# A change to a kernel

A Trainium2 kernel in Tile for eight cores. Each change is traced through the code before it is run; then its result is given, and at the end why.

## The inputs

From the reference program:

~~~python
D_MODEL = 2048
BATCH = 1
SEQ = 512
DEPTH = 1
CHUNK = 64
Q_BLOCK = 128
HEAD_DIM = 128
N_HEADS_DIFF = D_MODEL // 256
DIFF_QK_DIM = HEAD_DIM // 2
N_HEADS_FOX = D_MODEL // 256
WIDTH_DIFF = N_HEADS_DIFF * HEAD_DIM
WIDTH_FOX = N_HEADS_FOX * HEAD_DIM
D_IN_PROJ = 3 * WIDTH_DIFF + 3 * WIDTH_FOX + N_HEADS_FOX
D_FF = 4 * D_MODEL
EPS = 1e-6
OFF_QA = WIDTH_DIFF
OFF_KA = 2 * WIDTH_DIFF
OFF_VA = 3 * WIDTH_DIFF
OFF_QB = 3 * WIDTH_DIFF + WIDTH_FOX
OFF_KB = 3 * WIDTH_DIFF + 2 * WIDTH_FOX
OFF_VB = 3 * WIDTH_DIFF + 3 * WIDTH_FOX
kernel_name = "hybrid_diff_fox_gated_block"
_drawn_inputs = setup_float32
def setup_float32(seed: int = 0) -> dict:
    key = jax.random.key(0)
    ks = jax.random.split(key, 24)
    f32 = jnp.float32
    def dense(k, fan_in, fan_out):
        return jax.random.normal(k, (DEPTH, fan_in, fan_out), f32) * fan_in ** -0.5
    def gain(k, n):
        return 1.0 + 0.05 * jax.random.normal(k, (DEPTH, n), f32)
    def small(k, n, scale=0.01):
        return scale * jax.random.normal(k, (DEPTH, n), f32)
    return {
        "x": jax.random.normal(ks[0], (BATCH, SEQ, D_MODEL), f32),
        "norm_mix": gain(ks[1], D_MODEL),
        "w_in": dense(ks[2], D_MODEL, D_IN_PROJ),
        "b_forget": 2.0 + 0.5 * jax.random.normal(ks[3], (DEPTH, N_HEADS_FOX), f32),
        "qnorm_diff": gain(ks[4], DIFF_QK_DIM),
        "knorm_diff": gain(ks[5], DIFF_QK_DIM),
        "lambda_q1": small(ks[6], DIFF_QK_DIM, 0.1),
        "lambda_k1": small(ks[7], DIFF_QK_DIM, 0.1),
        "lambda_q2": small(ks[8], DIFF_QK_DIM, 0.1),
        "lambda_k2": small(ks[9], DIFF_QK_DIM, 0.1),
        "subln_diff": gain(ks[10], HEAD_DIM),
        "qnorm_fox": gain(ks[11], HEAD_DIM),
        "knorm_fox": gain(ks[12], HEAD_DIM),
        "w_branch_diff": dense(ks[13], WIDTH_DIFF, D_MODEL),
        "w_branch_fox": dense(ks[14], WIDTH_FOX, D_MODEL),
        "w_gate": dense(ks[15], D_MODEL, 2 * D_MODEL),
        "b_gate": small(ks[16], 2 * D_MODEL),
        "w_out": dense(ks[17], D_MODEL, D_MODEL),
        "norm_mlp": gain(ks[18], D_MODEL),
        "w_mlp_up": dense(ks[19], D_MODEL, D_FF),
        "w_mlp_down": dense(ks[20], D_FF, D_MODEL),
    }
def setup_float32(seed=0):
    import zlib
    import numpy as np
    out = dict(_drawn_inputs(seed))
    spreads = {}
    factors = {'qnorm_diff': 3.07,
     'lambda_q1': 132.872,
     'lambda_k2': 166.166,
     'qnorm_fox': 6.37,
     'knorm_fox': 7.322,
     'b_gate': 24.169,
     'lambda_k1': 4.879}
    for name, (base, spread) in spreads.items():
        noise = np.random.default_rng([zlib.crc32(name.encode()), seed]).standard_normal(out[name].shape)
        drawn = base * np.exp(spread * noise) if base else spread * noise
        out[name] = __import__('jax').numpy.asarray(drawn.astype(out[name].dtype))
    for name, factor in factors.items():
        out[name] = (out[name] * factor).astype(out[name].dtype)
    return out
def setup_inputs():
    return {k: jnp.asarray(v).astype(jnp.bfloat16) for k, v in setup_float32(0).items()}
~~~

## The kernel

This version passes the check below. Lines that stand in the diff are not repeated here, as marked.

~~~python
import heapq
from concourse import mybir
import concourse.bass as bass
from concourse.masks import make_identity
ALL = [list(range(8))]
BF = mybir.dt.bfloat16
F32 = mybir.dt.float32
ALU = mybir.AluOpType
AF = mybir.ActivationFunctionType
AX = mybir.AxisListType
EPS = 1e-6
NEG = -1.0e30
SYNC = mybir.DependencyInfo(mybir.DependencyClass.Sync, mybir.DependencyReason.DATA)
def input_shard_spec():
    c = ("core_a", "core_b", "hbm")
    return {
        "x": (None, None, c),
        "norm_mix": (None, c),
        "norm_mlp": (None, c),
        "w_branch_diff": (None, None, c),
        "w_branch_fox": (None, None, c),
        "w_out": (None, None, c),
        "w_mlp_up": (None, None, c),
        "w_mlp_down": (None, c, None),
    }
class Pipe:
    def __init__(self):
# ... lines 28 to 35 stand in the diff
            ready, _, gen = heapq.heappop(self.heap)
            self.now = max(self.now, ready)
            r = next(gen, None)
            if r is not None:
                self.now += r[0]
                self.add(gen, r[1])
    def mm(self, cost, fn):
        self.step(self.now)
        fn()
        self.now += cost
def kernel(tc, ins, outs):
    nc = tc.nc
    ET = mybir.EngineType
    with (
        tc.manual_schedule(engines={ET.PE, ET.DVE, ET.Activation, ET.Pool, ET.SP}),
        tc.sbuf_pool(name="big", bufs=1) as big,
        tc.sbuf_pool(name="cst", bufs=1) as cst,
        tc.sbuf_pool(name="wk", bufs=1) as wk,
        tc.psum_pool(name="ps", bufs=1) as ps,
    ):
        emit(tc, nc, ins, outs[0], big, cst, wk, ps)
def emit(tc, nc, ins, out, big, cst, wk, ps):
    V, A, P, T, S = nc.vector, nc.scalar, nc.gpsimd, nc.tensor, nc.sync
    def after(inst, earlier):
        tc.add_manual_dep(inst.ins, earlier.ins.name, SYNC, reason="load order")
    w_d = big.tile([128, 16, 385], BF, name="w_d", offset=0)
    w_f = big.tile([128, 16, 384], BF, name="w_f", offset=12320)
    wg = [big.tile([128, 16, 256], BF, name=f"wg{i}", offset=24608 + 8192 * i) for i in range(2)]
    hT = big.tile([128, 8, 2, 512], BF, name="hT", offset=40992)
    orv = [[big.tile([128, 8, 256], BF, name=f"orv{b}{h}", offset=57376 + 4096 * (2 * b + h)) for h in range(2)] for b in range(2)]
    mrv = [[big.tile([128, 8, 256], BF, name=f"mrv{h}{m}", offset=73760 + 4096 * (2 * h + m)) for m in range(2)] for h in range(2)]
    wb = big.tile([128, 16, 256], BF, name="wb", offset=90144)
    wo = big.tile([128, 16, 256], BF, name="wo", offset=98336)
    wu = big.tile([128, 16, 1024], BF, name="wu", offset=106528)
    def psa(nm):
        return ps.tile([128, 512], F32, name=nm, tag="a", bufs=4)
    def pstr(nm):
        return ps.tile([128, 1024], BF, name=nm, tag="tr", bufs=2)
    def pspv(nm):
        return ps.tile([128, 512], F32, name=nm, tag="pv", bufs=2)
    def gather(cc, sem, dst, src, pat="R p f -> S p R f"):
        inc = cc.remote_dma_broadcast_einops(dst, src, remote_sem=sem, repeat=pat)
        cc.wait_inc(sem, inc, acquire=[dst])
    xn = cst.tile([128, 4, 256], BF, name="xn")
    small = cst.tile([128, 2], BF, name="small")
    xsrc = ins["x"][0].rearrange("(t p) c -> p t c", p=128)
    A.dma_start(out=xn[:, 0:2, :], in_=xsrc[:, 0:2, :])
    A.dma_start(out=small[:], in_=ins["norm_mix"][0].rearrange("(k p) -> p k", p=128))
    A.dma_start(out=xn[:, 2:4, :], in_=xsrc[:, 2:4, :])
    pid = nc.sync.partition_id()
    pidv = nc.vector.partition_id()
    wgsrc = ins["w_gate"][0].rearrange("(k p) c -> p k c", p=128)
    def load_gate(b, k0, k1):
# ... lines 89 to 94 stand in the diff
    c1 = tc.collective(
        replica_groups=ALL,
        shared_outs=[ssr[:], hT[:]] + [o[:] for b in orv for o in b] + [m[:] for h in mrv for m in h],
        sems=13,
    )
    cc = c1.__enter__()
    sems = list(cc.sems)
    ones = cst.tile([128, 128], F32, name="ones")
    P.memset(ones[:], 1.0)
    onesb = cst.tile([128, 128], BF, name="onesb")
    P.memset(onesb[:], 1.0)
    expo = cst.tile([128, 4], F32, name="expo")
    P.memset(expo[:], -0.5)
    E = cst.tile([128, 512], F32, name="E")
    P.iota(E[:], pattern=[[1, 512]], base=-384, channel_multiplier=-1, allow_small_or_imprecise_dtypes=True)
    g1 = cst.tile([128, 2], F32, name="g1")
    V.tensor_copy(out=g1[:], in_=small[:])
    warm = psa("warm")
    def warmup(n):
        for _ in range(n):
            T.matmul(warm[:, 0:128], lhsT=ident[:], rhs=ident[:], start=True, stop=True)
    warmup(12)
    xT = cst.tile([128, 2, 512], BF, name="xT")
# ... lines 118 to 138 stand in the diff
    warmup(16)
    chain = []
    def load(o, i, depth=3):
        d = S.dma_start(out=o, in_=i)
        if len(chain) >= depth:
# ... lines 144 to 180 stand in the diff
        chain.append(d)
    load(wb[:, 0:8, :], ins["w_branch_diff"][0].rearrange("(k p) c -> p k c", p=128))
    load(wb[:, 8:16, :], ins["w_branch_fox"][0].rearrange("(k p) c -> p k c", p=128))
    wosrc = ins["w_out"][0].rearrange("(k p) c -> p k c", p=128)
    for k0 in (0, 8):
        load(wo[:, k0 : k0 + 8, :], wosrc[:, k0 : k0 + 8, :])
    wusrc = ins["w_mlp_up"][0].rearrange("(k p) c -> p k c", p=128)
    def load_up(k0):
        return load(wu[:, k0 : k0 + 2, :], wusrc[:, k0 : k0 + 2, :], depth=2)
    for k0 in range(0, 10, 2):
        load_up(k0)
    M = cst.tile([128, 128], BF, name="M")
    P.memset(M[:], 0.0)
    P.affine_select(out=M[:], in_=M[:], pattern=[[-1, 128]], compare_op=ALU.is_ge, fill=NEG, base=0, channel_multiplier=1)
    U = cst.tile([128, 128], F32, name="U")
    P.memset(U[:], -1.0)
    P.affine_select(out=U[:], in_=U[:], pattern=[[1, 128]], compare_op=ALU.is_ge, fill=0.0, base=0, channel_multiplier=-1)
    sl8 = cst.tile([128, 8], F32, name="sl8")
    for h in range(8):
        P.memset(sl8[:, h : h + 1], 2.0 ** -(h + 1))
    nsl = cst.tile([128, 1], F32, name="nsl")
    V.tensor_copy(out=nsl[:], in_=sl8[:, bass.ds(pidv, 1)])
    A.activation(out=E[:], in_=E[:], func=AF.Abs, scale=nsl[:])
    V.tensor_scalar(out=E[:], in0=E[:], scalar1=-1.0, scalar2=None, op0=ALU.mult)
    V.memset(E[0:64, 448:512], NEG)
    vx = cst.tile([128, 4], F32, name="vx")
    V.tensor_reduce(out=vx[:], in_=ssr[:].rearrange("p r t -> p t r"), axis=AX.X, op=ALU.add)
    V.tensor_scalar(out=vx[:], in0=vx[:], scalar1=1.0 / 2048, scalar2=EPS, op0=ALU.mult, op1=ALU.add)
    r1 = cst.tile([128, 4], F32, name="r1")
    P.tensor_tensor(out=r1[:], in0=vx[:], in1=expo[:], op=ALU.pow)
    evx = cst.tile([128, 4], F32, name="evx")
    V.tensor_scalar(out=evx[:], in0=vx[:], scalar1=EPS, scalar2=None, op0=ALU.mult)
    rhb = cst.tile([128, 4], BF, name="rhb")
    V.tensor_copy(out=rhb[:], in_=r1[:])
    rlo = cst.tile([128, 4], F32, name="rlo")
    V.tensor_tensor(out=rlo[:], in0=r1[:], in1=rhb[:], op=ALU.subtract)
    rd = wk.tile([128, 2, 4, 128], BF, name="rd")
    for j, r in enumerate((rhb, rlo)):
        V.tensor_tensor(out=rd[:, j], in0=ident[:].unsqueeze(1).to_broadcast([128, 4, 128]), in1=r[:].unsqueeze(2).to_broadcast([128, 4, 128]), op=ALU.mult)
    R1 = cst.tile([128, 512], F32, name="R1")
    gz = [cst.tile([128, 2, 2, 256], F32, name=f"gz{m}") for m in range(2)]
    def gate_evac(b, m, pg):
        V.tensor_tensor(out=gz[m][:, :, b, :], in0=pg[:].rearrange("p (h f) -> p h f", h=2), in1=R1[:].rearrange("p (h f) -> p h f", h=2), op=ALU.mult)
    pg = [psa(f"pgd{m}") for m in range(2)]
    for t in range(4):
        for k0, k1 in ((0, 8), (8, 16)) if t == 0 else ((0, 16),):
            for m in range(2):
                for k in range(k0, k1):
                    T.matmul(pg[m][:, t * 128 : (t + 1) * 128], lhsT=wg[0][:, k, m * 128 : (m + 1) * 128], rhs=hT[:, k // 2, k % 2, t * 128 : (t + 1) * 128], start=(k == 0), stop=(k == 15))
    pR = pspv("pR")
    for j in range(2):
        T.matmul(pR[:], lhsT=onesb[:], rhs=rd[:, j].rearrange("p t f -> p (t f)"), start=(j == 0), stop=(j == 1))
    A.copy(out=R1[:], in_=pR[:])
    for m in range(2):
        gate_evac(0, m, pg[m])
    sf = cst.tile([128, 12], F32, name="sf")
    V.tensor_copy(out=sf[:], in_=sm2[:])
    gq = cst.tile([128, 2], F32, name="gq")
    V.tensor_scalar(out=gq[:, 0:1], in0=sf[:, 0:1], scalar1=sf[:, 1:2], scalar2=64.0**-0.5, op0=ALU.mult, op1=ALU.mult)
    V.tensor_scalar(out=gq[:, 1:2], in0=sf[:, 2:3], scalar1=sf[:, 3:4], scalar2=128.0**-0.5, op0=ALU.mult, op1=ALU.mult)
    gsub = cst.tile([128, 1], F32, name="gsub")
    V.tensor_scalar(out=gsub[:], in0=sf[:, 4:5], scalar1=0.8, scalar2=None, op0=ALU.mult)
    hb = cst.tile([128, 4], F32, name="hb")
    V.tensor_scalar(out=hb[:], in0=sf[:, 8:12], scalar1=0.5, scalar2=None, op0=ALU.mult)
    lsum = cst.tile([128, 2], F32, name="lsum")
    ljunk = wk.tile([128, 64], F32, name="ljunk")
    for j in range(2):
        V.tensor_tensor_reduce(out=ljunk[:], in0=lamv[:, 2 * j, :], in1=lamv[:, 2 * j + 1, :], scale=1.0, scalar=0.0, op0=ALU.mult, op1=ALU.add, accum_out=lsum[:, j : j + 1])
    lexp = cst.tile([128, 2], F32, name="lexp")
    A.activation(out=lexp[:], in_=lsum[:], func=AF.Exp)
    neglam = cst.tile([128, 1], F32, name="neglam")
    V.tensor_scalar(out=neglam[:], in0=lexp[:, 1:2], scalar1=lexp[:, 0:1], scalar2=-0.2, op0=ALU.subtract, op1=ALU.add)
    kT = [cst.tile([128, 512], BF, name=f"kT{b}") for b in range(2)]
    vv = [[cst.tile([128, 128], BF, name=f"v{b}{t}") for t in range(4)] for b in range(2)]
    os_ = [[cst.tile([128, 256], BF, name=f"os{b}{h}") for h in range(2)] for b in range(2)]
# ... lines 256 to 262 stand in the diff
    y = cst.tile([128, 4], F32, name="y")
    cb_done = []
    def forget():
        ya = wk.tile([128, 4], F32, name="ya")
        A.activation(out=ya[:], in_=y[:], func=AF.Abs)
        A.activation(out=ya[:], in_=ya[:], func=AF.Exp, scale=-1.0)
        A.activation(out=ya[:], in_=ya[:], func=AF.Ln, bias=1.0)
        lf = wk.tile([128, 4], F32, name="lf")
        V.scalar_tensor_tensor(out=lf[:], in0=y[:], scalar=0.0, in1=ya[:], op0=ALU.min, op1=ALU.subtract)
        nx = wk.tile([128, 4], F32, name="nx")
        V.memset(nx[:, 0:1], 0.0)
        for t in range(1, 4):
            V.tensor_tensor(out=nx[:, t : t + 1], in0=nx[:, t - 1 : t], in1=lf[:, t - 1 : t], op=ALU.subtract)
# ... lines 276 to 287 stand in the diff
        sq = wk.tile([128, 256], F32, name="sq", bufs=2)
        A.activation(out=sq[:], in_=pq[:, 0:256], func=AF.Square, scale=float(w) ** -0.5)
        A.activation(out=vv[b][t][:], in_=pq[:, 256:384], func=AF.Copy, scale=r1[:, t : t + 1])
        if b == 0:
            V.tensor_scalar(out=y[:, t : t + 1], in0=pq[:, 384:385], scalar1=r1[:, t : t + 1], scalar2=sf[:, 5:6], op0=ALU.mult, op1=ALU.add)
        s4 = wk.tile([128, 4], F32, name="s4", bufs=2)
        V.tensor_reduce(out=s4[:, 0:ns], in_=sq[:].rearrange("p (s w) -> p s w", s=ns), axis=AX.X, op=ALU.add)
# ... lines 295 to 312 stand in the diff
            p = wk.tile([128, 2, 512], BF, name="p", bufs=2)
            for i in range(2):
# ... lines 315 to 334 stand in the diff
        pT = wk.tile([128, 512], BF, name="pT", bufs=2)
        if b == 0:
# ... lines 337 to 343 stand in the diff
        on = wk.tile([128, 128], BF, name="on", bufs=2)
        if b == 0:
            o2 = wk.tile([128, 128], F32, name="o2", bufs=2)
            so = wk.tile([128, 1], F32, name="so", bufs=2)
            A.activation(out=o2[:], in_=po[:, 0:128], func=AF.Square, scale=rc[:, 0:1], accum_out=so[:])
# ... lines 349 to 360 stand in the diff
        if b == 0:
# ... lines 362 to 368 stand in the diff
                d = load_up(k0)
# ... lines 370 to 375 stand in the diff
                if b == 0 or gf_done[m]:
                    tanh(b, m)
        tanhs_on.append(1)
    def tanh(b, m):
        g = gz[m][:, :, b, :]
        A.activation(out=g, in_=g, func=AF.Tanh, bias=hb[:, 2 * b + m : 2 * b + m + 1], scale=0.5)
    tanhs_on = []
    gf_done = [False, False]
    pipe = Pipe()
    for pair in range(2):
        pq = [psa(f"pqd{2 * pair + i}") for i in range(2)]
        for k in range(16):
            for i in range(2):
# ... lines 389 to 407 stand in the diff
    ms = [[wk.tile([128, 256], BF, name=f"ms{h}{m}") for m in range(2)] for h in range(2)]
    pb = {}
    def branch(h, m, b):
        if b == 0:
            pb[h, m] = psa(f"pb{h}{m}")
        for k in range(8):
            pipe.mm(131, lambda: T.matmul(pb[h, m][:, b * 256 : (b + 1) * 256], lhsT=wb[:, 8 * b + k, m * 128 : (m + 1) * 128], rhs=orv[b][h][:, k, :], start=(k == 0), stop=(k == 7)))
    for h in range(2):
        for m in range(2):
            branch(h, m, 0)
    pipe.step()
    for h in range(2):
        for m in range(2):
            branch(h, m, 1)
            gm = big.tile([128, 512], F32, name=f"gm{h}{m}", offset=32800 + 2048 * m)
            V.scalar_tensor_tensor(out=gm[:], in0=gz[m][:, h, :, :].rearrange("p b f -> p (b f)"), scalar=1.0, in1=pb[h, m][:], op0=ALU.add, op1=ALU.mult)
            V.tensor_tensor(out=ms[h][m][:], in0=gm[:, 0:256], in1=gm[:, 256:512], op=ALU.add)
            gather(cc, sems.pop(0), mrv[h][m][:], ms[h][m][:])
    c1.__exit__(None, None, None)
    xrv = [[big.tile([128, 8, 256], BF, name=f"xrv{h}{m}", offset=40992 + 4096 * (2 * h + m)) for m in range(2)] for h in range(2)]
    ssr2 = cst.tile([128, 8, 4], F32, name="ssr2")
    c2 = tc.collective(replica_groups=ALL, shared_outs=[x[:] for h in xrv for x in h] + [ssr2[:]], sems=5)
    cc = c2.__enter__()
    sems = list(cc.sems)
    x2T = cst.tile([128, 2, 512], BF, name="x2T")
    sq2 = big.tile([128, 2, 512], BF, name="sq2", offset=94240)
    xs = [[wk.tile([128, 256], BF, name=f"xs{h}{m}") for m in range(2)] for h in range(2)]
    for h in range(2):
        pw = [psa(f"pw{h}{m}") for m in range(2)]
        for mk in range(2):
            for m in range(2):
                for k in range(8):
                    T.matmul(pw[m][:, 0:256], lhsT=wo[:, 2 * k + mk, m * 128 : (m + 1) * 128], rhs=mrv[h][mk][:, k, :], start=(mk == 0 and k == 0), stop=(mk == 1 and k == 7))
        for m in range(2):
            po = pw[m]
            x2 = x2T[:, m, h * 256 : (h + 1) * 256]
            V.scalar_tensor_tensor(out=x2, in0=po[:, 0:256], scalar=0.5, in1=xT[:, m, h * 256 : (h + 1) * 256], op0=ALU.mult, op1=ALU.add)
            V.tensor_scalar(out=xs[h][m][:], in0=x2, scalar1=sf[:, 6 + m : 7 + m], scalar2=None, op0=ALU.mult)
            gather(cc, sems.pop(0), xrv[h][m][:], xs[h][m][:])
            A.activation(out=sq2[:, m, h * 256 : (h + 1) * 256], in_=x2, func=AF.Square)
    u = big.tile([128, 8, 512], BF, name="u", offset=32800)
# ... lines 449 to 455 stand in the diff
            pu = psa(f"pu{h}{mp}")
            for j in range(2):
                m = 2 * mp + j
                for mk in range(2):
                    for k in range(8):
                        mm = T.matmul(pu[:, j * 256 : (j + 1) * 256], lhsT=wu[:, 2 * k + mk, m * 128 : (m + 1) * 128], rhs=xrv[h][mk][:, k, :], start=(mk == 0 and k == 0), stop=(mk == 1 and k == 7))
            rl = big.tile([128, 2, 256], F32, name=f"rl{h}{mp}", offset=90144 + 2048 * (mp % 2))
            A.activation(out=rl[:], in_=pu[:].rearrange("p (j f) -> p j f", j=2), func=AF.Relu)
            V.tensor_tensor(out=u[:, 2 * mp : 2 * mp + 2, h * 256 : (h + 1) * 256], in0=rl[:], in1=rl[:], op=ALU.mult)
            if h == 0 and mp == 1:
                for k in range(8):
                    d = load(wdn[k][:], wdsrc[:, k, :])
                    if k == 0:
                        after(d, mm)
                pss = pspv("pss")
                for t in range(4):
                    for m in range(2):
                        T.matmul(pss[:, t : t + 1], lhsT=sq2[:, m, t * 128 : (t + 1) * 128], rhs=onesb[:, 0:1], start=(m == 0), stop=(m == 1))
# ... lines 474 to 492 stand in the diff
        off = 4096 * t + 1024 * q0
        arv.append(big.tile([128, 8, w], BF, name=f"arv{i}", offset=57376 + off))
# ... lines 495 to 528 stand in the diff
            if i > 0:
                finish(i - 1)
        finish(np_ - 1)
~~~

## The check

Each version is built for the chip and then run in the instruction-level simulator with its race detector on. The run must end, and the outputs must be finite and agree with the reference within bounds. A version can fail by a data race, a semaphore race, a deadlock, NaN or inf, wrong values, a read of memory that it has not written, or a refusal by the build. The simulator fills memory that was never written with NaN and refuses most reads of bytes that still belong to an earlier tile. Tile gives a tile its slot at its first write; tiles of one tag take their slots in the order in which the code first writes them, while other ready work may be reordered; a deadlock over slots is found when the kernel is built.

## Change 1, to the kernel above

~~~diff
--- before.py
+++ after.py
@@ -28,8 +28,12 @@
         self.now = 0.0
         self.heap = []
         self.n = 0
-    def add(self, gen, delay):
-        heapq.heappush(self.heap, (self.now + delay, self.n, gen))
+        self.free = {"A": 0.0, "D": 0.0, "P": 0.0}
+    def op(self, e, cost, t):
+        self.free[e] = max(self.free[e], t) + cost
+        return self.free[e] + 130
+    def add(self, gen, ready=None):
+        heapq.heappush(self.heap, (self.now if ready is None else ready, self.n, gen))
         self.n += 1
     def step(self, until=None):
         while self.heap and (until is None or self.heap[0][0] <= until):
@@ -89,6 +93,8 @@
         return S.dma_start(out=wg[b][:, k0:k1, :], in_=wgsrc[:, k0:k1, bass.ds(pid * 256 + 2048 * b, 256)])
     load_gate(0, 0, 4)
     load_gate(0, 4, 8)
+    wfl = ins["w_in"][0].rearrange("(k p) c -> p k c", p=128)
+    S.dma_start(out=w_d[:, :, 384:385], in_=wfl[:, :, bass.ds(pid + 6144, 1)])
     ident = cst.tile([128, 128], BF, name="ident")
     make_identity(nc, ident[:])
     ssr = cst.tile([128, 8, 4], F32, name="ssr")
@@ -118,21 +124,17 @@
     hs = [wk.tile([128, 2, 128], BF, name=f"hs{t}") for t in range(4)]
     ss = cst.tile([128, 4], F32, name="ss")
     junk = wk.tile([128, 256], F32, name="junk")
-    pth = pstr("pth")
+    pth = [ps.tile([128, 1024], BF, name=f"pth{t}", tag="tr" if t < 2 else "pv", bufs=2) for t in range(4)]
+    hops = []
     for t in range(4):
         for k in range(2):
-            T.transpose(pth[:, (2 * t + k) * 128 : (2 * t + k + 1) * 128], xn[:, t, k * 128 : (k + 1) * 128], ident[:])
-    hops = []
+            T.transpose(pth[t][:, k * 128 : (k + 1) * 128], xn[:, t, k * 128 : (k + 1) * 128], ident[:])
+        hops.append(V.tensor_tensor(out=hs[t][:], in0=pth[t][:, 0:256].rearrange("p (k f) -> p k f", k=2), in1=g1[:].unsqueeze(2).to_broadcast([128, 2, 128]), op=ALU.mult))
+        gather(cc, sems.pop(0), hT[:, :, :, t * 128 : (t + 1) * 128], hs[t][:], "R p k f -> S p R k f")
+        sq_last = A.activation(out=junk[:], in_=xn[:, t, :], func=AF.Square, accum_out=ss[:, t : t + 1])
+    gather(cc, sems.pop(0), ssr[:], ss[:])
     for t in range(4):
-        hops.append(V.tensor_scalar(out=hs[t][:, 0, :], in0=pth[:, t * 256 : t * 256 + 128], scalar1=g1[:, 0:1], scalar2=None, op0=ALU.mult))
-        A.activation(out=hs[t][:, 1, :], in_=pth[:, t * 256 + 128 : t * 256 + 256], func=AF.Copy, scale=g1[:, 1:2])
-        gather(cc, sems.pop(0), hT[:, :, :, t * 128 : (t + 1) * 128], hs[t][:], "R p k f -> S p R k f")
-        if t % 2 == 0:
-            V.tensor_tensor_reduce(out=junk[:], in0=xn[:, t, :], in1=xn[:, t, :], scale=1.0, scalar=0.0, op0=ALU.mult, op1=ALU.add, accum_out=ss[:, t : t + 1])
-        else:
-            A.activation(out=junk[:], in_=xn[:, t, :], func=AF.Square, accum_out=ss[:, t : t + 1])
-    gather(cc, sems.pop(0), ssr[:], ss[:])
-    V.tensor_copy(out=xT[:].rearrange("p k (t f) -> p t k f", t=4), in_=pth[:].rearrange("p (t k f) -> p t k f", t=4, k=2))
+        V.tensor_copy(out=xT[:, :, t * 128 : (t + 1) * 128], in_=pth[t][:, 0:256].rearrange("p (k f) -> p k f", k=2))
     for k0 in (8, 12):
         d = load_gate(0, k0, k0 + 4)
         after(d, hops[0])
@@ -144,37 +146,33 @@
             after(d, chain[-depth])
         chain.append(d)
         return d
-    wfl = ins["w_in"][0].rearrange("(k p) c -> p k c", p=128)
     sm2 = cst.tile([128, 12], BF, name="sm2")
     lamv = cst.tile([128, 4, 64], BF, name="lamv")
     def col(name):
         return ins[name][0].rearrange("(p o) -> p o", o=1)
     bgs = ins["b_gate"][0].rearrange("(b k p) -> p b k", p=128, b=2)
+    for j, nm in ((0, "qnorm_diff"), (1, "knorm_diff")):
+        A.dma_start(out=sm2[0:64, j : j + 1], in_=col(nm))
+        A.dma_start(out=sm2[64:128, j : j + 1], in_=col(nm))
+    for j, nm in ((2, "qnorm_fox"), (3, "knorm_fox"), (4, "subln_diff")):
+        A.dma_start(out=sm2[:, j : j + 1], in_=col(nm))
+    for j, nm in enumerate(("lambda_q1", "lambda_k1", "lambda_q2", "lambda_k2")):
+        A.dma_start(out=lamv[:, j, :], in_=ins[nm].broadcast_to([128, 64]))
+    A.dma_start(out=sm2[:, 6:8], in_=ins["norm_mlp"][0].rearrange("(k p) -> p k", p=128))
     little = [(sm2[:, 5:6], lambda: ins["b_forget"][:, bass.ds(pid, 1)].broadcast_to([128, 1]))]
-    for j, nm in ((0, "qnorm_diff"), (1, "knorm_diff")):
-        little.append((sm2[0:64, j : j + 1], lambda nm=nm: col(nm)))
-        little.append((sm2[64:128, j : j + 1], lambda nm=nm: col(nm)))
-    for j, nm in ((2, "qnorm_fox"), (3, "knorm_fox"), (4, "subln_diff")):
-        little.append((sm2[:, j : j + 1], lambda nm=nm: col(nm)))
-    for j, nm in enumerate(("lambda_q1", "lambda_k1", "lambda_q2", "lambda_k2")):
-        little.append((lamv[:, j, :], lambda nm=nm: ins[nm].broadcast_to([128, 64])))
-    little.append((sm2[:, 6:8], lambda: ins["norm_mlp"][0].rearrange("(k p) -> p k", p=128)))
     for b in range(2):
         little.append((sm2[:, 8 + 2 * b : 10 + 2 * b], lambda b=b: bgs[:, b, bass.ds(pid * 2, 2)]))
-    d = load(w_d[:, :, 384:385], wfl[:, :, bass.ds(pid + 6144, 1)])
-    after(d, hops[3])
     for k0 in range(0, 16, 4):
         for s in range(3):
-            load(w_d[:, k0 : k0 + 4, s * 128 : (s + 1) * 128], wfl[:, k0 : k0 + 4, bass.ds(pid * 128 + 1024 * s, 128)], depth=5)
+            d = load(w_d[:, k0 : k0 + 4, s * 128 : (s + 1) * 128], wfl[:, k0 : k0 + 4, bass.ds(pid * 128 + 1024 * s, 128)], depth=5)
+            if len(chain) == 1:
+                after(d, hops[3])
             if k0 > 0 and little:
                 o, i = little.pop(0)
                 S.dma_start(out=o, in_=i())
     for k0 in (0, 8):
         for s in range(3):
             load(w_f[:, k0 : k0 + 8, s * 128 : (s + 1) * 128], wfl[:, k0 : k0 + 8, bass.ds(pid * 128 + 3072 + 1024 * s, 128)])
-            if little:
-                o, i = little.pop(0)
-                S.dma_start(out=o, in_=i())
     for k0 in (0, 8):
         d = load_gate(1, k0, k0 + 8)
         after(d, chain[-3])
@@ -256,7 +254,7 @@
     cb = cst.tile([128, 512], F32, name="cb")
     osem = {(b, h): sems.pop(0) for b in range(2) for h in range(2)}
     def softmax(lg, bias, n, p, s):
-        nl = wk.tile([128, 512], F32, name="nl", bufs=3)
+        nl = wk.tile([128, 512], F32, name="nl", bufs=2)
         nm = wk.tile([128, 1], F32, name="nm", bufs=3)
         V.tensor_tensor_reduce(out=nl[:, 0:n], in0=lg, in1=bias, scale=-1.0, scalar=3.0e38, op0=ALU.add, op1=ALU.min, accum_out=nm[:])
         A.activation(out=p, in_=nl[:, 0:n], func=AF.Exp, bias=nm[:], scale=-1.0, accum_out=s)
@@ -276,12 +274,16 @@
         ul = wk.tile([128, 512], F32, name="ul")
         for t in range(4):
             V.tensor_scalar(out=ul[:, t * 128 : (t + 1) * 128], in0=U[:], scalar1=lf[:, t : t + 1], scalar2=nx[:, t : t + 1], op0=ALU.mult, op1=ALU.add)
-        yield 0, 5500
+        x = pipe.op("A", 1600, pipe.op("A", 200, pipe.now))
+        x = pipe.op("D", 1500, x)
+        pipe.free["A"] += 1280
+        yield 0, x + 40
         pc = pspv("pcum")
         T.matmul(pc[:], lhsT=ones[:], rhs=ul[:], start=True, stop=True)
         A.copy(out=cb[:], in_=pc[:])
+        pipe.op("A", 480, pipe.now + 1200)
         cb_done.append(1)
-        yield 1050, 0
+        yield 1050, pipe.now
     def attention(b, t, pq):
         n = (t + 1) * 128
         ns, w = (4, 64) if b == 0 else (2, 128)
@@ -295,18 +297,25 @@
         V.tensor_scalar(out=s4[:, 0:ns], in0=s4[:, 0:ns], scalar1=evx[:, t : t + 1], scalar2=None, op0=ALU.add)
         rs = wk.tile([128, 4], F32, name="rs", bufs=2)
         P.tensor_tensor(out=rs[:, 0:ns], in0=s4[:, 0:ns], in1=expo[:, 0:ns], op=ALU.pow)
+        x = pipe.op("A", 260, pipe.now + 190)
+        pipe.op("A", 250, x)
+        if b == 0:
+            pipe.op("D", 190, pipe.now + 190)
+        x = pipe.op("D", 130, pipe.op("D", 340, x))
+        yield 0, pipe.op("P", 350 + 160 * ns, x)
         qk = wk.tile([128, 256], BF, name="qk", bufs=2)
         V.tensor_tensor(out=qk[:].rearrange("p (s w) -> p s w", s=ns), in0=pq[:, 0:256].rearrange("p (s w) -> p s w", s=ns), in1=rs[:, 0:ns].unsqueeze(2).to_broadcast([128, ns, w]), op=ALU.mult)
-        yield 0, 2400
+        yield 0, pipe.op("D", 340, pipe.now) + 40
         pt = pstr(f"ptq{b}{t}")
         for j in range(2):
             T.transpose(pt[:, j * 128 : (j + 1) * 128], qk[:, j * 128 : (j + 1) * 128], ident[:])
         qT = wk.tile([128, 128], BF, name="qT", bufs=3)
         V.tensor_scalar(out=qT[:], in0=pt[:, 0:128], scalar1=gq[:, b : b + 1], scalar2=None, op0=ALU.mult)
         A.copy(out=kT[b][:, t * 128 : (t + 1) * 128], in_=pt[:, 128:256])
-        yield 130, 800
+        x = pipe.now + 330
+        yield 130, max(pipe.op("D", 190, x), pipe.op("A", 160, x)) + 40
         while b == 1 and not cb_done:
-            yield 0, 300
+            yield 0, pipe.now + 300
         s = wk.tile([128, 2], F32, name="s", bufs=2)
         rc = wk.tile([128, 2], F32, name="rc", bufs=3)
         if b == 0:
@@ -315,20 +324,29 @@
                 lg = psa(f"lg{t}{i}")
                 T.matmul(lg[:, 0:n], lhsT=qT[64 * i : 64 * i + 64, :], rhs=kT[0][64 * i : 64 * i + 64, 0:n], start=True, stop=True)
                 softmax(lg[:, 0:n], E[:, 384 - 128 * t : 512], n, p[:, i, 0:n], s[:, i : i + 1])
+            x = pipe.now
+            for i in range(2):
+                x = max(x, pipe.now + (i + 1) * n / 1.95) + 190
+                x = pipe.op("D", 90 + 1.04 * n, x)
+                x2 = pipe.op("A", 280 + 0.83 * n, x)
+                x = pipe.now
+            yield 2 * n / 1.95, x2
             V.reciprocal(out=rc[:], in_=s[:])
             c = wk.tile([128, 1], F32, name="c", bufs=2)
             V.tensor_scalar(out=c[:], in0=rc[:, 1:2], scalar1=s[:, 0:1], scalar2=neglam[:], op0=ALU.mult, op1=ALU.mult)
             pc = wk.tile([128, 512], BF, name="pc", bufs=2)
             V.scalar_tensor_tensor(out=pc[:, 0:n], in0=p[:, 1, 0:n], scalar=c[:], in1=p[:, 0, 0:n], op0=ALU.mult, op1=ALU.add)
-            yield n / 1.95, 1400 + 3.2 * n
+            yield 0, pipe.op("D", 530 + 1.04 * n, pipe.now) + 40
         else:
             pc = wk.tile([128, 512], BF, name="pf", bufs=2)
             lg = psa(f"lf{t}")
             T.matmul(lg[:, 0:n], lhsT=qT[:], rhs=kT[1][:, 0:n], start=True, stop=False)
             T.matmul(lg[:, n - 128 : n], lhsT=ident[:], rhs=M[:], start=False, stop=True)
             softmax(lg[:, 0:n], cb[:, 0:n], n, pc[:, 0:n], s[:, 0:1])
+            x = pipe.op("A", 280 + 0.83 * n, pipe.op("D", 90 + 1.04 * n, pipe.now + n / 1.95 + 260))
+            yield n / 1.95 + 66, x + 40
             V.reciprocal(out=rc[:, 0:1], in_=s[:, 0:1])
-            yield n / 1.95 + 66, 900 + 2.0 * n
+            pipe.op("D", 80, pipe.now)
         pt = pstr(f"ptp{b}{t}")
         for j in range(t + 1):
             T.transpose(pt[:, j * 128 : (j + 1) * 128], pc[:, j * 128 : (j + 1) * 128], ident[:])
@@ -337,7 +355,8 @@
             A.copy(out=pT[:, 0:n], in_=pt[:, 0:n])
         else:
             V.tensor_copy(out=pT[:, 0:n], in_=pt[:, 0:n])
-        yield n / 1.95, 450 + 1.0 * n
+        x = pipe.now + n / 1.95 + 190
+        yield n / 1.95, pipe.op("A", 60 + 0.83 * n, x) + 40 if b == 0 else pipe.op("D", 70 + 0.55 * n, x) + 40
         po = pspv(f"po{b}{t}")
         for j in range(t + 1):
             T.matmul(po[:, 0:128], lhsT=pT[:, j * 128 : (j + 1) * 128], rhs=vv[b][j][:], start=(j == 0), stop=(j == t))
@@ -349,12 +368,13 @@
             V.tensor_scalar(out=so[:], in0=so[:], scalar1=1.0 / 128, scalar2=EPS, op0=ALU.mult, op1=ALU.add)
             ro = wk.tile([128, 1], F32, name="ro", bufs=2)
             P.tensor_tensor(out=ro[:], in0=so[:], in1=expo[:, 0:1], op=ALU.pow)
-            yield n / 1.95, 1500
+            x = pipe.op("A", 340, pipe.now + n / 1.95 + 190)
+            yield n / 1.95, pipe.op("P", 510, pipe.op("D", 70, x))
             V.tensor_scalar(out=on[:], in0=po[:, 0:128], scalar1=ro[:], scalar2=rc[:, 0:1], op0=ALU.mult, op1=ALU.mult)
-            yield 0, 450
+            yield 0, pipe.op("D", 320, pipe.now) + 40
         else:
             V.tensor_scalar(out=on[:], in0=po[:, 0:128], scalar1=rc[:, 0:1], scalar2=None, op0=ALU.mult)
-            yield n / 1.95, 600
+            yield n / 1.95, pipe.op("D", 260, pipe.now + n / 1.95 + 190) + 40
         pt = pstr(f"pto{b}{t}")
         T.transpose(pt[:, 0:128], on[:], ident[:])
         dst = os_[b][t // 2][:, (t % 2) * 128 : (t % 2) * 128 + 128]
@@ -362,7 +382,9 @@
             V.tensor_scalar(out=dst, in0=pt[:, 0:128], scalar1=gsub[:], scalar2=None, op0=ALU.mult)
         else:
             last_o = V.tensor_copy(out=dst, in_=pt[:, 0:128])
+        x = pipe.op("D", 190, pipe.now + 260)
         if t % 2 == 1:
+            pipe.op("P", 50, x)
             gather(cc, osem[b, t // 2], orv[b][t // 2][:], os_[b][t // 2][:])
         if b == 1 and t == 3:
             for k0 in range(10, 16, 2):
@@ -370,6 +392,7 @@
                 if k0 == 10:
                     after(d, last_o)
             tanhs()
+        yield 66, pipe.now
     def tanhs():
         for m in range(2):
             for b in range(2):
@@ -389,19 +412,20 @@
                 t = 2 * pair + i
                 pipe.mm(198, lambda: T.matmul(pq[i][:, 0:385], lhsT=hT[:, k // 2, k % 2, t * 128 : (t + 1) * 128], rhs=w_d[:, k, :], start=(k == 0), stop=(k == 15)))
         for i in range(2):
-            pipe.add(attention(0, 2 * pair + i, pq[i]), 100 + 1200 * i)
+            pipe.add(attention(0, 2 * pair + i, pq[i]))
         if pair == 1:
-            pipe.add(forget(), 1400)
+            pipe.add(forget(), pipe.now + 600)
     for t in range(4):
         pq = psa(f"pqf{t}")
         for k in range(16):
             pipe.mm(197, lambda: T.matmul(pq[:, 0:384], lhsT=hT[:, k // 2, k % 2, t * 128 : (t + 1) * 128], rhs=w_f[:, k, :], start=(k == 0), stop=(k == 15)))
-        pipe.add(attention(1, t, pq), 100)
+        pipe.add(attention(1, t, pq))
     for m in range(2):
         pgf = psa(f"pgf{m}")
         for k in range(16):
             pipe.mm(263, lambda: T.matmul(pgf[:], lhsT=wg[1][:, k, m * 128 : (m + 1) * 128], rhs=hT[:, k // 2, k % 2, :], start=(k == 0), stop=(k == 15)))
         gate_evac(1, m, pgf)
+        pipe.op("D", 600, pipe.now + 190)
         gf_done[m] = True
         if tanhs_on:
             tanh(1, m)
@@ -449,7 +473,10 @@
     wdn = [big.tile([128, 2048], BF, name=f"wdn{k}", offset=4096 * k if k < 6 else 24608 + 4096 * (k - 6)) for k in range(8)]
     wdsrc = ins["w_mlp_down"][0].rearrange("(k p) c -> p k c", p=128)
     ss2 = cst.tile([128, 4], F32, name="ss2")
-    x2n = cst.tile([128, 4, 256], BF, name="x2n")
+    xsel = [wk.tile([128, 2, 2048], BF, name="xsel0"), big.tile([128, 2, 2048], BF, name="xsel1", offset=98336)]
+    for x in xsel:
+        P.memset(x[:], 0.0)
+    v2 = cst.tile([128, 4], F32, name="v2")
     r2 = cst.tile([128, 4], F32, name="r2")
     for h in range(2):
         for mp in range(4):
@@ -474,19 +501,18 @@
                 V.tensor_copy(out=ss2[:], in_=pss[:, 0:4])
                 gather(cc, sems.pop(0), ssr2[:], ss2[:])
                 c2.__exit__(None, None, None)
-            if h == 1 and mp < 2:
-                for t in (2 * mp, 2 * mp + 1):
+            if h == 1 and mp == 1:
+                V.tensor_reduce(out=v2[:], in_=ssr2[:].rearrange("p r t -> p t r"), axis=AX.X, op=ALU.add)
+                V.tensor_scalar(out=v2[:], in0=v2[:], scalar1=1.0 / 2048, scalar2=EPS, op0=ALU.mult, op1=ALU.add)
+                V.reciprocal(out=r2[:], in_=v2[:])
+            if h == 1 and mp in (1, 2):
+                for t in (2 * mp - 2, 2 * mp - 1):
                     pt = pstr(f"ptn{t}")
                     for m in range(2):
                         T.transpose(pt[:, m * 128 : (m + 1) * 128], x2T[:, m, t * 128 : (t + 1) * 128], ident[:])
-                    V.tensor_copy(out=x2n[:, t, :], in_=pt[:, 0:256])
-            if h == 1 and mp == 2:
-                V.tensor_reduce(out=r2[:], in_=ssr2[:].rearrange("p r t -> p t r"), axis=AX.X, op=ALU.add)
-                V.tensor_scalar(out=r2[:], in0=r2[:], scalar1=1.0 / 2048, scalar2=EPS, op0=ALU.mult, op1=ALU.add)
-                V.reciprocal(out=r2[:], in_=r2[:])
-    pieces = [(0, 0, 4), (1, 0, 4), (2, 0, 4), (3, 0, 2), (3, 2, 3), (3, 3, 4)]
+                    V.tensor_scalar(out=xsel[t // 2][:, t % 2, bass.ds(pidv * 256, 256)], in0=pt[:, 0:256], scalar1=v2[:, t : t + 1], scalar2=None, op0=ALU.mult)
+    pieces = [(t, q, q + 2) for t in range(3) for q in (0, 2)] + [(3, 0, 2), (3, 2, 3), (3, 3, 4)]
     np_ = len(pieces)
-    base = {}
     arv, frv = [], []
     for i, (t, q0, q1) in enumerate(pieces):
         w = 64 * (q1 - q0)
@@ -495,34 +521,29 @@
         frv.append(big.tile([128, 8, w], BF, name=f"frv{i}", offset=73760 + off))
     with tc.collective(replica_groups=ALL, shared_outs=[a[:] for a in arv] + [f[:] for f in frv], sems=2 * np_) as cc:
         sems = list(cc.sems)
-        parts = {}
         def finish(i):
             t, q0, q1 = pieces[i]
             w = 64 * (q1 - q0)
             fs = wk.tile([128, w], BF, name=f"fs{i}")
             if t < 3:
-                pr = wk.tile([128, 256], F32, name="acc")
+                pr = wk.tile([128, 128], F32, name="acc", bufs=2)
                 V.tensor_reduce(out=pr[:], in_=arv[i][:].rearrange("p r f -> p f r"), axis=AX.X, op=ALU.add)
             else:
                 pr = pspv(f"pr{i}")
                 for r in range(8):
                     T.matmul(pr[:, 0:w], lhsT=ident[:], rhs=arv[i][:, r, :], start=(r == 0), stop=(r == 7))
-            V.scalar_tensor_tensor(out=fs[:], in0=pr[:, 0:w], scalar=r2[:, t : t + 1], in1=x2n[:, t, 64 * q0 : 64 * q1], op0=ALU.mult, op1=ALU.add)
+            V.tensor_scalar(out=fs[:], in0=pr[:, 0:w], scalar1=r2[:, t : t + 1], scalar2=None, op0=ALU.mult)
             gather(cc, sems.pop(0), frv[i][:], fs[:])
-            S.dma_start(out=out[0, t * 128 : (t + 1) * 128, :].rearrange("p (r f) -> p r f", r=8)[:, :, 64 * q0 : 64 * q1], in_=frv[i][:])
+            S.dma_start(out=out[0, t * 128 : (t + 1) * 128, 512 * q0 : 512 * q1].rearrange("p (r f) -> p r f", r=8), in_=frv[i][:])
         for i, (t, q0, q1) in enumerate(pieces):
             w = 64 * (q1 - q0)
-            part = big.tile([128, 8, w], BF, name=f"part{i}", offset=90144 + (4096 * (i % 2) if t < 3 else 4096 + 1024 * q0))
+            part = big.tile([128, 8, w], BF, name=f"part{i}", offset=90144 + 4096 * (t % 2) + 1024 * q0)
+            flat = part[:].rearrange("p r f -> p (r f)")
             for q in range(q0, q1):
                 pd = psa(f"pd{t}{q}")
                 for k in range(8):
-                    T.matmul(pd[:].rearrange("p (r f) -> p r f", r=8), lhsT=u[:, k, t * 128 : (t + 1) * 128], rhs=wdn[k][:].rearrange("p (r q f) -> p r q f", r=8, q=4)[:, :, q, :], start=(k == 0), stop=(k == 7))
-                dst = part[:, :, 64 * (q - q0) : 64 * (q - q0) + 64]
-                src = pd[:].rearrange("p (r f) -> p r f", r=8)
-                if q % 2 == 0:
-                    V.tensor_copy(out=dst, in_=src)
-                else:
-                    A.copy(out=dst, in_=src)
+                    T.matmul(pd[:], lhsT=u[:, k, t * 128 : (t + 1) * 128], rhs=wdn[k][:, q * 512 : (q + 1) * 512], start=(k == 0), stop=(k == 7))
+                V.tensor_tensor(out=flat[:, 512 * (q - q0) : 512 * (q - q0) + 512], in0=pd[:], in1=xsel[t // 2][:, t % 2, q * 512 : (q + 1) * 512], op=ALU.add)
             sem = sems.pop(0)
             inc = cc.remote_dma_broadcast_einops(arv[i][:], part[:], remote_sem=sem, rearrange="R p S f -> S p R f")
             cc.wait_inc(sem, inc, acquire=[arv[i][:]])
~~~

### Trace

1. Hunks in order.
- `Pipe`: `op` models the A, D and P engines; the second yielded value becomes an absolute ready time.
- The forget column of `w_d` is loaded early.
- `pth` becomes four tiles, tags "tr" and "pv"; `hs` is made by V alone; `xT` is copied per t.
- Small loads move to A's queue; `little` shrinks to 3 entries.
- `nl` goes from 3 to 2 bufs.
- `forget` and `attention` get new yields and ready times, hence a new instruction order.
- The tail gets `xsel0` (wk), `xsel1` (big, 98336) and `v2`; `x2n` goes.
- There are nine pieces, 18 semaphores, contiguous `wdn` columns, and the residual is added before the reduction.

2. Does the front of the kernel have its bytes and slots? `pth[0..1]` take both "tr" banks and `pth[2..3]` both "pv" banks. The `xT` copies release them before `pR`. `V.tensor_tensor` has one PSUM input and one SBUF input, which the Trainium skill permits. Semaphores popped from c1: 4+1+4+4 = 13. For the first `load`, `len(chain) == 1` holds after the append. The 3 `little` entries meet 9 pops; columns 0 to 11 of `sm2` are all written.

3. Does it fit? Padding each tile to 32 bytes: `big` ends at 106528+32768 = 139296. `cst`: 26624 of large tiles, 2560 of middle ones, 768 small = 29952. `wk`: with `nl` 4096, `p` 4096, `xsel0` 8192, `acc` 1024, `fs` 2048 and the rest, 43168. The sum is 212416 against about 212,800, leaving about 400 bytes. Dropping one `nl` is what makes it fit.

4. Tail arithmetic. `xsel` is zero except at `pidv * 256`, where x2·v2 stands. Summed over eight cores and multiplied by `r2` = 1/v2, it returns x2. Piece (t,0,2) covers columns 0:1024 as 8 blocks of 128; `out[... 512 * q0 : 512 * q1]` uses the same split. `v2` is written at `mp == 1`, ahead of its first use on V. `xsel1` covers the bytes of `wo`, whose last reads come earlier in the code. `part` for t odd ends at 98336, exactly below `xsel1`. 18 pops meet `sems=2 * np_`.

5. The order of issue. Which tiles stay live over a yield? `pt` and `lg` are evacuated in the step that fills them. `pq` lives until `qk`, and `po` until `on`. "pv" has 2 slots. The question: can a third `po` be traced before the first one's `on`? The engines are manually scheduled, so each keeps code order, and PE would then wait for a V instruction further down V's list. The trips can be computed, since `Pipe` is plain Python.

6. First trips, time 0 at the end of pair 0. Attention (0,0): `qk` 2430, transposes about 3080, `lg` about 3860. Attention (0,1): `qk` 3420, ahead of that `lg`, so `lg01` finds a bank. `po00` is traced at about 8040. Pair 1 ends near 7055, whereupon (0,2) and (0,3) push D to 9620 and P to 10940. `forget` at 7655 pushes D to 12680 and A to 12330, so that `on00`, due at 14316, comes at about 14740. `pcum` comes at about 13030, beside `po00`: two in "pv"; `po01` comes at about 15460, with `po00` gone. `on01` is at about 17760. These close.

7. Middle trips. The fox attentions start at about 10273, 14736, 19265 and 23139 (16·197 = 3152 each, plus step costs).
- (0,2): `lg` 15314, `rc` 18430, `ptp` 21187. Here A is booked to 23798, so with 60+0.83·384 = 379 it is booked to 24177, and `po02` is due at 24347.
- (0,3): `rc` 20285, `ptp` 23229; A goes to 25795, and `po03` is due at 25965.
- (1,0): `lf0` 20485, `ptp` 23968; D goes to 25740 and then 25880, and `po10` is due at 26050.
- (1,1): `qk` 20527, its `kT` step at 24017.
`rc` has 3 bufs: (0,2), (0,3) and (1,0) fill it exactly.

8. When is `on02`? At 23140 the first step of (1,3) books A to 25310, D to 25660 and P to 26460. Then `po02`'s step books A to 26295, D (70) to 26495 and P (510) to 27135; `yield n / 1.95, pipe.op("P", 510, ...)` gives 27265. So `po02` 24347, `po03` 25965 and `po10` 26050 all come before `on02` at 27265. That is three tiles for `bufs=2`.

9. Does that only delay PE? `po10`'s matmul waits for `po02` to be released by `V.tensor_scalar(out=on[:], in0=po[:, 0:128], scalar1=ro[:] ...`. Between them stands (1,1): its `lf1` step is due ahead of `on02`. That step puts `T.matmul(lg[:, 0:n], ...)` behind `po10` on PE and `V.tensor_tensor_reduce(... in0=lg ...)` ahead of `on02` on V. PE's `po10` waits for V's `on02`; V stands before it at the reduce of `lf1`; that waits for PE's matmul behind `po10`. This is a cycle.

10. Is it fragile? The gap between `lf1` and `on02` is about 900 ns, and that between `po10` and `on02` about 1200. The hand sums are approximate. Before the change, `on` followed `po` by a fixed 1500, and the stages were spaced by constants; now the booked queue on A stretches that span.

11. Weighing. Front, space, tail layout and values close. The fault is the slot cycle on tag "pv" in the attention interleave. It does not depend on run-time timing, as the order is fixed when the code is traced. The build should find PE and DVE waiting on each other. What remains uncertain is the hand simulation of the heap. The forecast is a deadlock.

Verdict before the run: it deadlocks (chance of passing: 25 in 100).

### Result

The version deadlocked.

~~~text
concourse.bass_interp.DeadlockException: Deadlock detected!
Tile rc_875 (needed by I-933, InstReciprocal from kernel.py::348) is waiting for a slot of tag 'rc' (without tag= or offset=, a tile's tag is its name) of pool 'wk' (bufs=3); all of that tag's slots are held by rc_760, rc_783, rc_853.
Tile po10_955 (needed by I-956, InstMatmult from kernel.py::362) is waiting for a slot of tag 'pv' of pool 'ps' (bufs=2); all of that tag's slots are held by po02_921, po03_942.
If the tiles on a line above must be live at the same time, raise bufs= for their tag or give some of them another tag.
Core 0, ins I-938, InstTensorCopy from kernel.py::357 deadlocked waiting for instruction I-933, InstReciprocal from kernel.py::348 to start in instruction I-938
Core 0, ins I-951, InstTensorScalarPtr from kernel.py::368 deadlocked waiting for instruction I-938, InstTensorCopy from kernel.py::357 to start in instruction I-951
Core 0, ins I-953, InstTensorTensor from kernel.py::370 deadlocked waiting for instruction I-951, InstTensorScalarPtr from kernel.py::368 to complete in instruction I-953
Core 0, ins I-958, InstTensorScalarPtr from kernel.py::376 deadlocked waiting for instruction I-956, InstMatmult from kernel.py::362 to complete in instruction I-958
Core 0, ins I-958, InstTensorScalarPtr from kernel.py::376 deadlocked waiting for instruction I-951, InstTensorScalarPtr from kernel.py::368 to start in instruction I-958
Core 0, ins I-963, InstMatmult from kernel.py::343 deadlocked waiting for instruction I-956, InstMatmult from kernel.py::362 to start in instruction I-963
Core 0, ins I-964, InstMatmult from kernel.py::344 deadlocked waiting for instruction I-963, InstMatmult from kernel.py::343 to start in instruction I-964
Core 0, ins I-967, InstCustomDveAnt from kernel.py::259 deadlocked waiting for instruction I-964, InstMatmult from kernel.py::344 to complete in instruction I-967
[cut]
~~~

## Trying a fix

Steps 8 and 9 found the "pv" half: `po10_955` waits while `po02_921` and `po03_942` hold both banks. The message adds what step 7 missed. I-933, line 348, is followed within its step by two transposes before copy I-938, so it is (1,1)'s reciprocal. `rc_875` is a fourth `rc`, held up by three older attentions; counted back, these are (0,2), (0,3) and (1,0). Their `on` comes later on V, so V blocks itself. The matmul I-963 behind `po10` belongs to (1,2). The list is cut. The new ready times set this off: nothing bounds how many attentions are open. PSUM is full (4 + 2 + 2 banks), so `bufs=` cannot cure "pv". A repair must bound the overlap; doing so at the fox `pipe.add` keeps attentions in order and covers every two-slot tag.

~~~diff
--- before.py
+++ after.py
@@ -36,6 +36,6 @@
         heapq.heappush(self.heap, (self.now if ready is None else ready, self.n, gen))
         self.n += 1
-    def step(self, until=None):
-        while self.heap and (until is None or self.heap[0][0] <= until):
+    def step(self, until=None, keep=0):
+        while len(self.heap) > keep and (until is None or self.heap[0][0] <= until):
             ready, _, gen = heapq.heappop(self.heap)
             self.now = max(self.now, ready)
@@ -420,4 +420,5 @@
         for k in range(16):
             pipe.mm(197, lambda: T.matmul(pq[:, 0:384], lhsT=hT[:, k // 2, k % 2, t * 128 : (t + 1) * 128], rhs=w_f[:, k, :], start=(k == 0), stop=(k == 15)))
+        pipe.step(keep=1)
         pipe.add(attention(1, t, pq))
     for m in range(2):
~~~

At most two generators are open once a fox attention is added, so `po`, `rc`, `s`, `pf`, `pT` and `on` fit two slots each. Space is unchanged. While the four diff attentions and `forget` drain, their overlap still rests on modelled times: `on00` should precede `po01`, and `on01` precede `po02`. `lf3` should be traced well before the four `pb` tiles fill tag "a". The tail, never reached before, may hide another fault. A pass is likelier than not. Chance of passing: 75 in 100.

The patched version passed the check.

The run confirms that bounding the overlap at the fox `pipe.add` removes both shortages; nothing was run on a chip. The patch cures the fault, with more order than needed: each fox attention waits until at most one generator is left, so overlap among fox attentions, and with the generators still open before them, is cut to two at a time. "covers every two-slot tag" is false for the diff attentions: four and `forget` can still be open, uncounted, and a count of "pv" tiles belongs there too.

## Why change 1 failed

A slot frees only after its tile's last access, and engines under manual scheduling keep code order. So a tile is safe if it finds a slot whose last access was traced before the tile's first write; otherwise the wait points forward, and it deadlocks where it closes a cycle, as when an engine waits for its own later instruction.

The older kernel had the same `bufs=3` for `rc` and two "pv" slots, but fixed delays such as `yield n / 1.95, 1500` kept `on` near `po`.

On a chip. The build stops while the instructions are being ordered, so no program exists and nothing reaches a chip.

The trace in hindsight. The forecast was right. Step 8 decided it: "three tiles for `bufs=2`" holds, and so does the order `po02`, `po03`, `po10` ahead of the `on` of (0,2). The `rc` shortage was missed.

Step 7 is false at "its `kT` step at 24017": I-933, a later step of (1,1), precedes `po03_942`. Hence "fill it exactly" stopped one `rc` short.

Step 9 is false at "Between them stands (1,1)": its reciprocal had already been traced. I-958, in the step of `po10`, already closes the cycle. Step 10's gap of "about 900 ns" from `lf1` to `on02` is false with it, since `lf1` was traced before I-933.

The patched version passed with the tail and the space of change 1 as they were.

To carry over. When a change reorders interleaved generators on in-order engines, list for every tag each tile that lives across a yield, small per-partition ones like `rc` included. Compare the number begun before the oldest one's last reader with `bufs`. Where it is larger and no slot's last access was traced before the next tile's first write, a wait points forward, and the question is whether it closes a cycle.
